# A change to a kernel

A Trainium2 kernel in Tile. Each change is traced through the code before it is run; then its result is given, and at the end why.

## The inputs

From the reference program:

~~~python
D_MODEL = 1024
BATCH = 1
SEQ = 1024
DEPTH = 1
PLE_DIM = 256
NORM_EPS = 1e-6
S5_WIDTH = 512
S5_GROUP = 16
S5_GROUPS = S5_WIDTH // S5_GROUP
S5_STATE = 64
S5_DT_MIN = 1e-3
S5_DT_MAX = 1e-1
LRU_WIDTH = 1280
LRU_HEADS = 10
LRU_HEAD_DIM = LRU_WIDTH // LRU_HEADS
LRU_C = 8.0
CONV_WIDTH = 4
IN_SPLITS = (
    S5_WIDTH,
    2 * S5_WIDTH,
    2 * S5_WIDTH + LRU_WIDTH,
    2 * S5_WIDTH + 2 * LRU_WIDTH,
    2 * S5_WIDTH + 2 * LRU_WIDTH + D_MODEL,
)
IN_COLS = 2 * S5_WIDTH + 2 * LRU_WIDTH + 2 * D_MODEL
kernel_name = 'hybrid_s5_rglru_gated_parallel'
~~~

The reference program's inputs, by name, type and shape:

~~~text
x: float32 [1, 1024, 1024]
p: float32 [1, 1, 1024, 256]
g_pre: float32 [1, 1024]
w_in: float32 [1, 1024, 5632]
s5_a_re: float32 [1, 32, 64]
s5_a_im: float32 [1, 32, 64]
s5_log_dt: float32 [1, 32]
s5_b_re: float32 [1, 32, 64, 16]
s5_b_im: float32 [1, 32, 64, 16]
s5_c_re: float32 [1, 32, 16, 64]
s5_c_im: float32 [1, 32, 16, 64]
s5_d: float32 [1, 512]
w_glu: float32 [1, 512, 1024]
w_bs: float32 [1, 512, 1024]
conv_w: float32 [1, 4, 1280]
conv_b: float32 [1, 1280]
lru_w_a: float32 [1, 10, 128, 128]
lru_b_a: float32 [1, 1280]
lru_w_x: float32 [1, 10, 128, 128]
lru_b_x: float32 [1, 1280]
lru_lambda: float32 [1, 1280]
w_bl: float32 [1, 1280, 1024]
w_out: float32 [1, 1024, 1024]
g_post: float32 [1, 1024]
w_ple: float32 [1, 256, 1024]
w_ple_gate: float32 [1, 1024, 1024]
~~~

## The kernel

This version passes the check below. Parts that the changes do not touch are left out, as marked.

~~~python
import math
from contextlib import ExitStack
import concourse.bass as bass
import concourse.tile as tile
from concourse import mybir
from concourse._compat import with_exitstack
from concourse.masks import make_identity
F32 = mybir.dt.float32
F32R = mybir.dt.float32r
I32 = mybir.dt.int32
AF = mybir.ActivationFunctionType
ALU = mybir.AluOpType
PSUM = bass.MemoryType.PSUM
DRAM = bass.MemoryType.DRAM
P = 128
NT = 1024
HT = 512
ND = 8
NS = 4
NL = 10
EPS = 1e-6
MAGIC = 12582912.0
LOG2E = 1.4426950408889634
LN2_HI = 0.693359375
LN2_LO = -2.12194440e-4
TWO_PI = (6.28125, 0.0019340515136718750, 1.2552365660667419e-06, -4.6957524e-10)
# ... lines 27 to 33 stand in the diff
        first = len(blocks)
        blocks.extend(names)
        return (first, len(names))
    def cut(c):
        for o in range(0, c[1], 4):
            quads.append(("plain", c, o, min(4, c[1] - o)))
    def col(name, m, ks):
        return [(name, k, m) for k in ks]
# ... lines 42 to 66 stand in the diff
                pairs("w_glu", [(4 + j, j) for j in js], NS)
        if d == 0:
            for ks in (range(0, 4), range(4, 8), range(8, 10)):
                plain(col("w_bl", 0, ks) + col("w_bl", 1, ks))
        elif d > 1:
            for ks in (range(0, 8), range(8, 10)):
                plain(col("w_bl", d, ks))
    for d in range(0, ND, 4):
        pairs("w_bs", [(d, d + 1), (d + 2, d + 3)], NS)
    def outs(m, ks):
        cut(chunk(col("w_out", m, ks) + col("w_out", m + 2, ks)))
# ... lines 78 to 80 left out
    for m in range(0, ND, 2):
        c0, c1 = (chunk(col("w_out", m + i, range(ND))) for i in range(2))
        quads.extend((part, c0, c1, 4) for part in ("O2", "S3", "S1", "O4" if m else "S4"))
    for m, ks in ((1, hi), (5, hi), (4, hi)):
        outs(m, ks)
    cs = [chunk(col("w_ple_gate", m, range(ND))) for m in range(ND)]
    for h in range(2):
        if not h:
            for ks in (lo, hi):
                cut(chunk(col("w_ple_gate", 0, ks) + col("w_ple_gate", 1, ks)))
        for c in cs[0 if h else 2:]:
# ... lines 92 to 98 stand in the diff
    def __init__(self, ctx, tc, src):
        self.nc = tc.nc
        self.src = src
        self.rawp = ctx.enter_context(tc.tile_pool(name="wraw", bufs=self.RAW))
        self.tmp = ctx.enter_context(tc.tile_pool(name="wtmp", bufs=1))
        self.ring = ctx.enter_context(tc.tile_pool(name="wring", bufs=self.RING))
        self.raws = {}
        self.live = [[], []]
        self.loads = 0
        self.fetched = 0
        self.ready = []
        self.done = []
# ... lines 111 to 113 left out
    def load(self, c):
        if c[1] == 2:
            t = self.tmp.tile([P, 2 * P], F32, tag="rawg", name=f"wraw{self.loads}")
        else:
            t = self.rawp.tile([P, 8 * P], F32, tag="raw", name=f"wraw{self.loads}")
        self.loads += 1
        self.nc.sync.dma_start(t[:, :c[1] * P], self.src[:, c[0] * P:(c[0] + c[1]) * P])
        return t
    def fetch(self, upto):
        while self.fetched <= min(upto, len(QUADS) - 1):
            q = QUADS[self.fetched]
            need = 2 if q[0] in FIRST else 1 if q[0] == "plain" and q[2] == 0 else 0
            small = need == 1 and q[1][1] == 2
# ... lines 127 to 139 stand in the diff
        while len(self.ready) <= min(upto, len(QUADS) - 1):
            i = len(self.ready)
            self.fetch(i)
            q = QUADS[i]
            s = self.sums
            if q[0] == "O2" and len(self.done) < i:
                return
            def add(name, a, b, op, into=None):
                if into is None:
                    s[name] = self.tmp.tile([P, HT], F32, tag=name, name=f"w{name}_{i}")
                else:
                    s[name] = s[into]
# ... lines 152 to 161 stand in the diff
                add("S1", "A21", "A22", ALU.add)
                add("S2", "S1", "A11", ALU.subtract)
            if q[0] in ("S4", "O4"):
                add("S4", "A12", "S2", ALU.subtract, "S2")
            if q[0] == "S3":
                add("S3", "A11", "A21", ALU.subtract, "A21")
            self.ready.append((s[q[0].replace("O", "S")], 4))
    def make(self, upto):
        nc = self.nc
        while len(self.done) <= min(upto, len(QUADS) - 1):
            i = len(self.done)
            self.sum(i)
            src, n = self.ready[i]
# ... lines 175 to 177 left out
            nc.scalar.activation(hi, src, AF.Copy)
            self.owed.append((i, lo, src, hi))
            self.done.append(t)
    def lows(self, upto):
        while self.owed and self.owed[0][0] <= upto:
            _, lo, src, hi = self.owed.pop(0)
            self.nc.vector.tensor_tensor(lo, src, hi.bitcast(F32), ALU.subtract)
    def next(self):
        self.make(self.pos)
        self.lows(self.pos)
        t = self.done[self.pos]
        n = QUADS[self.pos][3]
        self.pos += 1
        return [(t[:, 0, b, :], t[:, 1, b, :]) for b in range(n)]
    def ahead(self, held=1):
        n = self.pos + self.RING - 1 - held
        self.make(n)
        self.lows(n - 1)
        self.fetch(n + 8)
        self.sum(n + 2)
@with_exitstack
def tile_hybrid_trunk(
    ctx: ExitStack,
    tc: tile.TileContext,
    x: bass.AP,
    p: bass.AP,
    w: bass.AP,
    cpar: bass.AP,
    spar: bass.AP,
    out: bass.AP,
):
    nc = tc.nc
# ... lines 210 to 217 stand in the diff
    def page(i, name, dt=F32R):
        return page_pool[i].tile([P, 2 * NT], dt, tag=f"pg{i}", name=name)
    ple_d = dram.tile([ND, P, NT], F32, name="ple_d")
    sgl_d = dram.tile([ND, P, NT], F32, name="sgl_d")
# ... lines 222 to 228 stand in the diff
        t = const.tile(shape, dt, name=name)
        if value is not None:
            V.memset(t, value)
        return t
    ones = cst([P, P], "ones", 1.0)
    ident = cst([P, P], "ident")
    make_identity(nc, ident)
    halfpi = cst([P, 1], "halfpi", math.pi / 2)
    cp_t = cst([P, sum(n for _, n in CPAR)], "cp_t")
    sp8 = cst([P, NL], "sp8")
    nsp8 = cst([P, NL], "nsp8")
# ... lines 240 to 244 left out
    gpre, gpost, conv_w, conv_b, b_a, b_x = (
        cp[n] for n in ("g_pre", "g_post", "conv_w", "conv_b", "b_a", "b_x"))
    HALF = [slice(0, HT), slice(HT, NT)]
    def split(hi, lo, src, eng=None):
        S.activation(hi, src, AF.Copy)
        (eng or V).tensor_tensor(lo, src, hi.bitcast(F32), ALU.subtract)
    def three(ps, wb, xb, start, stop, more=False):
        (wh, wl), (xh, xl) = wb, xb
        T.matmul(ps, wh, xh, start=start, stop=False, skip_group_check=more)
        T.matmul(ps, wh, xl, start=False, stop=False, skip_group_check=more)
# ... lines 255 to 260 stand in the diff
            if next(g, bg) is bg:
                bg.remove(g)
    def drain():
        while bg:
            tick()
    def plain(nk, rhs, name, halves=(0, 1), wblocks=None):
        ps = {h: bank(f"ps_{name}_{h}") for h in halves}
        k = 0
        while k < nk:
            if wblocks is None:
                W.ahead()
            for wb in (wblocks or W.next()):
                for h in halves:
                    three(ps[h], wb, rhs(k, h), k == 0, k == nk - 1)
                k += 1
# ... lines 276 to 283 stand in the diff
                wb += W.next()
            n = len(wb) // 2
            for k in range(k0, k0 + n):
                pre(k)
                if k % 2 == 0:
                    W.ahead(2)
                for t in range(2):
                    for h in range(2):
# ... lines 292 to 298 stand in the diff
            q = W.next()
            for i in rng:
                for k in range(kh):
                    three(banks[i], q[i * kh + k], ops[op](k), start and k == 0, k == kh - 1, not start)
            tick()
        def banks(n):
# ... lines 305 to 312 stand in the diff
        ys = banks("Y")
        run("T2", ys, True)
        for i in rng:
            V.tensor_tensor(u2[i], u2[i], ys[i], ALU.add)
        post()
        run("B21", xs, False)
        for i in rng:
# ... lines 320 to 327 stand in the diff
            for i in rng:
                V.tensor_tensor(c22[i], c22[i] if n else u2[i], bs[i], ALU.add)
                if n:
                    done(i, "22", c22[i])
            post()
        for n, (_, bs, which, op) in enumerate(mid):
            run(op, bs, False)
            for i in rng:
                c = dest(i, which)
                c = u2[i] if n and c is None else c
                V.tensor_tensor(c, u2[i], bs[i], ALU.add)
                done(i, which, c)
            post()
    def build_ops(q, ops, lo_eng):
        q11, q12, q21, q22 = q
        split(*ops["B11"], q11, lo_eng())
        split(*ops["B22"], q22, lo_eng())
        yield
        V.tensor_tensor(q11, q12, q11, ALU.subtract)
        V.tensor_tensor(q12, q22, q12, ALU.subtract)
        V.tensor_tensor(q22, q22, q11, ALU.subtract)
        split(*ops["T2"], q22, lo_eng())
        yield
        split(*ops["B21"], q21, lo_eng())
        V.tensor_tensor(q21, q21, q22, ALU.subtract)
        split(*ops["T3"], q12, lo_eng())
        yield
        split(*ops["T1"], q11, lo_eng())
        split(*ops["T4"], q21, lo_eng())
        yield
    def tok_rstd(v, ssq, n, name, res, diag):
        nch = n // P
        ps = px.tile([P, HT], F32, tag="px", name=f"pst_{name}")
# ... lines 361 to 365 left out
        V.tensor_scalar(var, ps[:, :nch], 1.0 / (ND * P), EPS, ALU.mult, ALU.add)
        S.activation(sd, var, AF.Sqrt)
# ... lines 368 to 373 left out
        for h in range(n // HT):
            pb = px.tile([P, HT], F32, tag="px", name=f"psb_{name}_{h}")
# ... lines 376 to 382 left out
            res.append(pb)
        yield
    def pexp(take, src, n):
        x0, kf, q, e, m1 = (take(n) for _ in range(5))
# ... lines 387 to 391 left out
        V.tensor_scalar(kf, kf, MAGIC, None, ALU.subtract)
# ... lines 393 to 407 left out
        V.tensor_scalar(q, sc, 0.5, None, ALU.subtract)
# ... lines 409 to 415 left out
    def weave(*gens):
        gens = list(gens)
        while gens:
            for g in list(gens):
                if next(g, weave) is weave:
                    gens.remove(g)
            yield
# ... lines 423 to 430 stand in the diff
    prob = pctx.enter_context(tc.tile_pool(name="prob", bufs=1))
    pro = pctx.enter_context(tc.tile_pool(name="pro", bufs=1))
    x_half = [pool.tile([P, 4, NT], F32, name=f"xt{i}") for i, pool in enumerate((pro, prob))]
    def xt(k, s=slice(0, NT)):
        return x_half[k // 4][:, k % 4, s]
    def two_rows(i, name, dt=F32):
        return page(i, name, dt).rearrange("p (k n) -> p k n", k=2)
    sdp = two_rows(9, "sdp")
    ssq = sdp[:, 0]
    pf, p_hi, p_lo = two_rows(12, "pf"), two_rows(3, "p_hi", F32R), two_rows(6, "p_lo", F32R)
    sqs = [two_rows(i, f"sqs{i}") for i in (0, 1)]
    ple_sb = [two_rows(i, f"ple_sb{i}") for i in (4, 5, 13, 2)]
    scratch = page(8, "scratch", F32)
    NPAR = sum(n for _, n in SPAR)
    NPT = NPAR - 2048
    pt = scratch[:, :NPT]
    braw = page(7, "braw", F32)
    ET = mybir.EngineType
    ctx.enter_context(tc.manual_schedule(engines={ET.PE, ET.DVE, ET.Activation, ET.Pool}))
# ... lines 450 to 461 left out
    def load_x(ks):
        for k in ks:
            nc.sync.dma_start(xt(k), x[k * P:(k + 1) * P, :])
    W.fetch(0)
    for k in range(2):
        for h in range(2):
            nc.sync.dma_start(pf[:, k, HALF[h]], p[k * P:(k + 1) * P, HALF[h]])
    nc.sync.dma_start(cp_t, cpar)
    nc.sync.dma_start(pt, spar[:, :NPT])
    W.fetch(1)
    load_x(range(0, 3))
    W.fetch(2)
# ... lines 474 to 489 left out
    def s5_params():
# ... lines 491 to 503 left out
        ex1, _ = yield from pexp(take, ex_in, 58)
# ... lines 505 to 547 left out
        kq, sn, cs, cosm = (take(160) for _ in range(4))
# ... lines 549 to 553 left out
        S.activation(sn, ph, AF.Sin, scale=0.5)
        S.activation(cs, ph, AF.Sin, scale=-0.5, bias=halfpi)
# ... lines 556 to 598 left out
        def wide(t, sign):
            if sign:
                s_ = take(32)
                G.tensor_tensor(s_, t, sgn.to_broadcast([P, 32]), ALU.mult)
                t = s_
            return t.unsqueeze(2).to_broadcast([P, 32, 16])
        b1, b2, bt = (g32(braw[:, 512 * j:512 * j + 512]) for j in range(3))
        yield
        zrb, zis = wide(zr, False), wide(zi, True)
        G.tensor_tensor(bb_1, b1, zrb, ALU.mult)
        G.tensor_tensor(bt, b2, zis, ALU.mult)
        G.tensor_tensor(bb_1, bb_1, bt, ALU.subtract)
        yield
        zib, zrs = wide(zi, False), wide(zr, True)
# ... lines 613 to 617 left out
    def prep_steps(n):
        for _ in range(n):
            next(prep, None)
    def prep_exp(n):
        for _ in range(n):
            if not seen:
                seen.extend(["exp"] * (next(prep) == "exp"))
    def prep_until(mark):
        while next(prep, mark) != mark:
            pass
    prep_exp(24)
    def square(k):
        sq = sqs[k % 2][:, k // 2 % 2] if k else ssq
        if k == 1:
            G.tensor_tensor(sq, xt(k), xt(k), ALU.mult)
        else:
            S.activation(sq, xt(k), AF.Square)
        if k:
            for h in range(2) if k == ND - 1 else (slice(None),):
                s = HALF[h] if k == ND - 1 else h
                V.tensor_tensor(ssq[:, s], ssq[:, s], sq[:, s], ALU.add)
                if k < 7:
                    prep_exp(3)
    rb = []
    stats = tok_rstd(pro.tile([P, 4 * ND], F32, name="rs_pre"), ssq, NT, "pre", rb, sdp[:, 1])
    squares = {0: (0,), 1: (1, 2), 2: (3,), 3: (4, 5), 4: (6, 7)}
    for m in range(ND):
        if m % 2 == 0:
            wb = W.next()
# ... lines 647 to 661 stand in the diff
        if m == 3:
            W.fetch(11)
    for _ in stats:
        pass
    hq = {n: [quarter(page(i0 + j, f"h{n}{j}")) for j in range(2)]
          for n, i0 in (("B11", 0), ("B21", 4), ("B12", 10), ("B22", 12))}
    def hplain(k, h):
        hi, lo = hq[f"B{1 + k // 4}{1 + h}"]
        return hi[:, k % 4, :], lo[:, k % 4, :]
    def h_hi(k):
        for h in range(2):
            xs = xt(k, HALF[h])
            V.scalar_tensor_tensor(xs, xs, gpre[:, k:k + 1], rb[h], ALU.mult, ALU.mult)
            S.activation(hplain(k, h)[0], xs, AF.Copy)
    def h_build(k):
        if k == 0:
            h_hi(0)
        elif 0 < k < ND - 1:
            h_hi(k + 1)
        for h in range(2):
            hi, lo = hplain(k, h)
            (G if k in ((4, 7), (0, 2, 3, 4))[h] else V).tensor_tensor(lo, xt(k, HALF[h]), hi.bitcast(F32), ALU.subtract)
        if k <= 0:
            h_hi(k + 1)
        if k == ND - 1:
            prep_until("den")
    def u_out(m, ps, tile):
        for h in range(2):
            up = tile(h).rearrange("p (j k) -> p j k", j=8)
            S.activation(up.rearrange("p j k -> p k j"), ps[h].rearrange("p (k j) -> p k j", j=8), AF.Copy)
# ... lines 692 to 734 stand in the diff
    cc = wk.tile([P, 2, 512], F32, tag="cc", name="cc")
    nc.sync.dma_start(cc, spar[:, NPT + 1024:].rearrange("p (r n) -> p r n", r=2))
    c_1, c_2 = (g32(cc[:, i]) for i in range(2))
    cosv = cosp[:, 32:].rearrange("p (m i) -> p m i", m=8)
    sinv = sinp[:, 32:].rearrange("p (m i) -> p m i", m=8)
    s5 = {}
    def s5_table(hb):
        i0 = 2 * hb
        tt = wk.tile([P, 2, 2, P], F32, tag="tt", name=f"tt{hb}", bufs=2)
        s5["tt", hb] = tt
        sb = wk.tile([P, 2, 2, 64], F32, tag="sb", name=f"sb{hb}")
        V.memset(tt[:, 0, :, 0:1], 1.0)
        V.memset(tt[:, 1, :, 0:1], 0.0)
        for m in range(7):
            n = 1 << m
            er = cosv[:, m + 1, i0:i0 + 2].unsqueeze(1).unsqueeze(3).to_broadcast([P, 2, 2, n])
            ei = sinv[:, m + 1, i0:i0 + 2].unsqueeze(1).unsqueeze(3).to_broadcast([P, 2, 2, n])
            src = tt[:, :, :, 0:n]
            dst = tt[:, :, :, n:2 * n]
            V.tensor_tensor(dst, src, er, ALU.mult)
            V.tensor_tensor(sb[:, :, :, :n], src, ei, ALU.mult)
            V.tensor_tensor(dst[:, 0], dst[:, 0], sb[:, 1, :, :n], ALU.subtract)
            V.tensor_tensor(dst[:, 1], dst[:, 1], sb[:, 0, :, :n], ALU.add)
# ... lines 758 to 761 left out
    def s5_out_weights(hb):
        if hb == 0:
            G.tensor_tensor(cc[:, 0], cc[:, 0], sgn.to_broadcast([P, 512]), ALU.mult)
        ca = wk.tile([P, 4, 9, 16], F32, tag="ca", name=f"ca{hb}", bufs=2)
# ... lines 766 to 771 left out
        G.tensor_tensor(ca, ca, t9, ALU.subtract)
    def s5_main(hb, table, before):
        b, i0, g0 = hb // 2, 2 * hb, 4 * (hb % 2)
        ta = wk.tile([P, 2, 2, P], F32, tag="ta", name=f"ta{hb}")
# ... lines 776 to 796 left out
        ps = px.tile([P, HT], F32, tag="px", name=f"pwin{hb}")
# ... lines 798 to 803 left out
        ps = px.tile([P, HT], F32, tag="px", name=f"pkt{hb}")
# ... lines 805 to 812 left out
        pin = px.tile([P, 2, 2, P], F32, tag="px", name=f"pin{hb}")
# ... lines 814 to 818 left out
        for g2 in range(2):
            for r in range(2):
                S.activation(pq[64 * g2:64 * g2 + 64, r], pin[64 * r:64 * r + 64, :, g2, :], AF.Copy)
# ... lines 822 to 824 left out
        V.tensor_tensor(ta, pq, cosb, ALU.mult)
        V.tensor_tensor(tb, pq, sinb, ALU.mult)
        V.tensor_tensor(q[:, 0], ta[:, 0], tb[:, 1], ALU.add)
        V.tensor_tensor(q[:, 1], ta[:, 1], tb[:, 0], ALU.subtract)
# ... lines 829 to 834 left out
        next(table, None)
        e = P - 1
        V.tensor_tensor(ta, q, cosb, ALU.mult)
# ... lines 838 to 840 left out
        for g2 in range(2):
            s = slice(64 * g2, 64 * g2 + 64)
            V.tensor_tensor(q[:64, :, g2, 1:], ta[s, 0, :, :e], tb[s, 1, :, :e], ALU.subtract)
            V.tensor_tensor(q[64:, :, g2, 1:], ta[s, 1, :, :e], tb[s, 0, :, :e], ALU.add)
        next(table, None)
        yield
        def finish():
            for _ in table:
                pass
            ysb = wk.tile([P, 4, P], F32, tag="ysb", name=f"ysb{hb}")
            ps = px.tile([P, HT], F32, tag="px", name=f"py{hb}")
# ... lines 852 to 856 left out
            S.activation(ysb.rearrange("p g k -> p (g k)"), ps, AF.Gelu_apprx_tanh)
            nc.sync.dma_start(y_d[b][:, :, g0:g0 + 4].rearrange("j c g k -> (j c) g k"), ysb)
        return finish
    def s5_all():
        yield from s5_table(0)
        s5_out_weights(0)
        before = lambda: None
        for hb in range(8):
# ... lines 865 to 968 stand in the diff
        return t, {n: (lambda k, v=v: (v[:, 0, k, :], v[:, 1, k, :])) for n, v in t.items()}
    gops = {}
    gel = []
    def gel_load():
        for i in range(2):
            gel.append(page(i, f"gel{i}", F32).rearrange("p (k j c) -> p k j c", k=2, j=8))
# ... lines 975 to 1026 stand in the diff
              for a in range(4)]
        yield from build_ops(
            gq, {n: [v[:, s].rearrange("p k (c j) -> p k c j", j=8) for s in range(2)] for n, v in gt.items()},
            iter((G, G, V, V, G, V, V)).__next__)
    def ylr(k, h):
        return yl[k][:, 0, HALF[h]], yl[k][:, 1, HALF[h]]
    def bl(ds):
        gs = {}
        for d in ds:
            for h in range(2):
                gs[d, h] = h2.tile([P, HT], F32, tag=f"g{d % 2}{h}", name=f"blg{d}{h}")
                nc.sync.dma_start(gs[d, h], sgl_d[d][:, HALF[h]])
        ps = two(NL, ylr, "bl") if len(ds) > 1 else [plain(NL, ylr, f"bl{ds[0]}")]
        for t, d in enumerate(ds):
            for h in range(2):
                V.tensor_tensor(gs[d, h], gs[d, h], ps[t][h], ALU.mult)
                nc.sync.dma_start(ms_d[d][:, HALF[h]], gs[d, h])
    bg.append(gel_build())
    bl((0, 1))
    bl((2,))
    drain()
    ysf = [page(i, f"ysf{i}", F32).rearrange("p (k n) -> p k n", k=2) for i in range(2)]
    for js, kk in (((0, 2), 0), ((1, 3), 1)):
        for i in range(2):
            nc.sync.dma_start(ysf[i][:, kk, :], sil_d[js[i]])
    et = quarter(page(11, "et", F32))
    ec = [h2.tile([P, HT], F32, tag=f"g0{i}", name=f"ec{i}") for i in range(2)]
    def glu(kk):
        def dest(i, which):
            return {"12": None, "22": ec[i], "21": et[:, 2 + i, :]}[which]
        def done(i, which, v):
            y = ysf[i][:, kk, HALF[int(which[1]) - 1]]
            if which[0] == "1":
                t = et[:, 2 + i, :]
                S.activation(t, v, AF.Sigmoid)
                V.tensor_tensor(y, y, t, ALU.mult)
            if which == "21":
                V.tensor_tensor(y, y, v, ALU.mult)
            elif which == "12":
                V.tensor_tensor(y, y, ec[i], ALU.mult)
        strassen(gops, 2, 2, [et[:, i, :] for i in range(2)], f"E{kk}", dest, done)
    glu(0)
    glu(1)
# ... lines 1070 to 1077 stand in the diff
    bg.append(ys_build())
    for d in range(3, ND):
        bl((d,))
    drain()
    mpg = ((7, 8, 12, 13), (14, 15, 16, 17))
    def quads8(idx, name):
        t = [[quarter(page(idx[2 * s + q], f"{name}{s}{q}")) for q in range(2)] for s in range(2)]
        return lambda s, k: t[s][k // 4][:, k % 4, :]
    mg = {q: quarter(page(i, f"mg{q}", F32)) for q, i in ((11, 3), (21, 4), (12, 5), (22, 6))}
    mop = {}
    def op(name, i):
        mop[name] = [quarter(page(i + s, f"m{name}{s}")) for s in range(2)]
    def lagged(lo, src, hi, eng=None, copy=False):
        if copy:
            V.tensor_copy(hi, src)
        else:
            S.activation(hi, src, AF.Copy)
        late.append((eng or V, lo, src, hi))
        flush(1)
    def flush(n=0):
        while len(late) > n:
            eng, lo, src, hi = late.pop(0)
            eng.tensor_tensor(lo, src, hi.bitcast(F32), ALU.subtract)
    def op_split(name, k, src, copy=False):
        lagged(mop[name][1][:, k, :], src, mop[name][0][:, k, :], V, copy)
    op("B11", 7)
    op("B21", 9)
    gsp = [quarter(page(i, f"gsp{i}", F32)) for i in (0, 11)]
    mlp = quarter(page(1, "mlp", F32))
    ftp = quarter(page(2, "ftp", F32))
    slot = [0, 0]
    todo, late, mls = [], [], []
    def prefetch():
        while len(mls) < min(len(todo), 3):
            _, _, row, h = todo[len(mls)]
            slot[1] += 1
            ml = mlp[:, slot[1] % 4, :]
            nc.sync.dma_start(ml, ms_d[row][:, HALF[h]])
            mls.append(ml)
    def merge(n):
        for _ in range(min(n, len(todo))):
            g, v, row, h = todo.pop(0)
            ml = mls.pop(0)
# ... lines 1121 to 1128 left out
    for d in range(0, ND, 4):
        def dest(i, which, d=d):
            return None if which == "12" else ftp[:, 2 * int(which[1]) - 2 + i, :]
        def done(i, which, v, d=d):
            row, h = d + 2 * i + int(which[0]) - 1, int(which[1]) - 1
            n = slot[0] = slot[0] + 1
            g = gsp[n // 4 % 2][:, n % 4, :]
            nc.sync.dma_start(g, sgs_d[row][:, HALF[h]])
            if which == "11":
                V.tensor_tensor(g, g, v, ALU.mult)
                v = None
            todo.append((g, v, row, h))
            prefetch()
        u2 = [h2.tile([P, HT], F32, tag=f"g{d // 4}{i}", name=f"Fu{i}{d}") for i in range(2)]
# ... lines 1143 to 1146 left out
    def out_ops():
        merge(len(todo))
        yield
        tmp = quarter(page(1, "mtmp", F32))
        op("T2", 12)
        op("T3", 14)
        for k in range(4):
            q11, q12, q22 = (mg[q][:, k, :] for q in (11, 12, 22))
# ... lines 1155 to 1185 left out
    sq = [h2.tile([P, HT], F32, tag=f"g{i}0", name=f"sq{i}") for i in range(2)]
# ... lines 1187 to 1208 left out
        for k, wb in enumerate(W.next()):
            three(ps, wb, (hi[:, k, :], lo[:, k, :]), start and k == 0, k == 3, not start)
        tick()
    xs = [bank(f"oX{p}") for p in range(4)]
# ... lines 1213 to 1224 left out
        ps = bank(f"oY{p_}")
# ... lines 1226 to 1229 left out
        ps = bank(f"oZ{p_}")
        product(ps, "T3", True)
        V.tensor_tensor(c21, u, ps, ALU.add)
        ps = bank(f"oW{p_}")
# ... lines 1234 to 1237 left out
        ps = bank(f"oV{p_}")
# ... lines 1239 to 1241 left out
    drain()
# ... lines 1243 to 1256 left out
        for _ in st:
# ... lines 1258 to 1268 left out
    def gate_half(h, hl):
        def rhs(k, _):
            return hl(0, k), hl(1, k)
# ... lines 1272 to 1281 left out
        for m in range(ND):
            pl = plp[:, m % 4, :]
            nc.sync.dma_start(pl, ple_d[m][:, HALF[h]])
            sb = sbp[:, m % 4, :]
# ... lines 1286 to 1295 left out
            for c in range(2):
                cs = slice(c * HT // 2, (c + 1) * HT // 2)
# ... lines 1298 to 1303 left out
    for name, row in (("T4", 1), ("T4", 3), ("T4", 5), ("T4", 7), ("B21", 4), ("B21", 6)):
        c, ps = mixt(row, 0), bank(f"oV{row}")
# ... lines 1306 to 1309 left out
    drain()
    bg.append(post_half(0))
    gate_half(1, x1hl[1])
    drain()
    gate_half(0, x1hl[0])
def kernel(**inputs):
# ... lines 1316 to 1329 left out
    def stacked(re, im):
        def rows(t):
            return t.transpose(1, 0, 2).reshape(64, 512)
# ... lines 1333 to 1358 left out
    aps = [
        nc.dram_tensor(n, t.shape, mybir.dt.from_np(t.dtype), kind="ExternalInput").ap()
        for n, t in arrays.items()
    ]
    aps.append(nc.dram_tensor("out_t", (NT, NT), F32, kind="ExternalOutput").ap())
# ... lines 1364 to 1367 left out
~~~

## The check

Each version is built for the chip and then run in the instruction-level simulator with its race detector on. The run must end, and the outputs must be finite and agree with the reference within bounds. A version can fail by a data race, a semaphore race, a deadlock, NaN or inf, wrong values, a read of memory that it has not written, or a refusal by the build. The simulator fills memory that was never written with NaN and refuses most reads of bytes that still belong to an earlier tile. Tile gives a tile its slot at its first write; tiles of one tag take their slots in the order in which the code first writes them, while other ready work may be reordered; a deadlock over slots is found when the kernel is built.

## Change 1, to the kernel above

~~~diff
--- before.py
+++ after.py
@@ -27,7 +27,6 @@
 CPAR = (("g_pre", 8), ("g_post", 8), ("lam", 10), ("b_a", 10), ("b_x", 10), ("conv_b", 10), ("conv_w", 40))
 SPAR = (("a_re", 48), ("a_im", 48), ("log_dt", 48), ("d_skip", 32), ("b", 1024), ("c", 1024))
 PARTS = ("A11", "S2", "A12", "S3", "S1", "A22", "S4")
-PARTS_EARLY_12 = ("A11", "S2", "A12", "S1", "S3", "S4", "A22")
 def weight_plan():
     blocks, quads = [], []
     def chunk(names):
@@ -42,25 +41,31 @@
     def plain(names):
         for o in range(0, len(names), 8):
             cut(chunk(names[o:o + 8]))
-    def pairs(name, rows, nk, gates=None, parts=PARTS):
+    def pairs(name, rows, nk, parts=PARTS):
         h = nk // 2
         lo, hi = range(h), range(h, nk)
         c0 = chunk([b for ks in (lo, hi) for r in rows for b in col(name, r[0], ks)])
         c1 = chunk([b for ks in (lo, hi) for r in rows for b in col(name, r[1], ks)])
-        for n, part in enumerate(parts):
+        for part in parts:
             quads.append((part, c0, c1, 4))
-            if n == 0 and gates is not None:
-                plain([("w_a", gates, 0), ("w_x", gates, 0)])
     for m in range(0, ND, 2):
         plain(col("w_ple", m, range(2)) + col("w_ple", m + 1, range(2)))
     for m in range(0, NS, 2):
         for ks in (range(4), range(4, ND)):
             plain(col("w_in", m, ks) + col("w_in", m + 1, ks))
-    for m in (36, 38, 40, 42, 28, 30, 32, 34, 4):
-        pairs("w_in", [(m, m + 1)], ND)
+    for m in (*range(36, 44), *range(28, 36), 4, 5):
+        plain(col("w_in", m, range(ND)))
+    def gated(m, head):
+        c = chunk(col("w_in", m, range(ND)))
+        quads.append(("plain", c, 0, 4))
+        if head >= 0:
+            plain([("w_a", head, 0), ("w_x", head, 0)])
+        quads.append(("plain", c, 4, 4))
     for m in range(NL):
-        pairs("w_in", [(8 + m, 18 + m)], ND, m - 1 if m else None, PARTS_EARLY_12)
-    pairs("w_in", [(6, 7)], ND, NL - 1)
+        gated(8 + m, m - 1)
+        plain(col("w_in", 18 + m, range(ND)))
+    gated(6, NL - 1)
+    plain(col("w_in", 7, range(ND)))
     for d in range(ND):
         if d == 3:
             for js in ((0, 2), (1, 3)):
@@ -92,7 +97,16 @@
             cut(c)
     return blocks, quads
 BLOCKS, QUADS = weight_plan()
-FIRST = {"A11": 6, "O2": 3}
+FIRST = ("A11", "O2")
+def chunk_users():
+    last, begun = {}, {}
+    for i, q in enumerate(QUADS):
+        for c in q[1:2] if q[0] == "plain" else q[1:3]:
+            if q[0] in FIRST or q[0] == "plain" and q[2] == 0:
+                begun[c] = i
+            last[begun[c], c] = i
+    return last
+LAST = chunk_users()
 class Weights:
     RING = 6
     RAW = 4
@@ -127,13 +141,9 @@
             live = self.live[small] = [i for i in self.live[small] if i >= len(self.done) - len(self.owed)]
             if need + len(live) > (1 if small else self.RAW):
                 return
-            if need:
-                last = self.fetched + (FIRST[q[0]] if need == 2 else 1 if q[1][1] > 4 else 0)
-                last += q[0] == "A11" and self.fetched + 1 < len(QUADS) and QUADS[self.fetched + 1][0] == "plain"
-                live += [last] * need
-                self.raws[self.fetched] = [self.load(c) for c in q[1:1 + need]]
-            elif q[0] == "plain":
-                self.raws[self.fetched] = self.raws[self.fetched - 1]
+            for c in q[1:1 + need]:
+                live.append(LAST[self.fetched, c])
+                self.raws[c] = self.load(c)
             self.fetched += 1
     def sum(self, upto):
         G = self.nc.gpsimd
@@ -152,10 +162,10 @@
                 G.tensor_tensor(s[name], s[a], s[b], op)
             if q[0] == "plain":
                 _, c, o, n = q
-                self.ready.append((self.raws[i][0][:, o * P:(o + n) * P], n))
+                self.ready.append((self.raws[c][:, o * P:(o + n) * P], n))
                 continue
             if q[0] in FIRST:
-                r0, r1 = self.raws[i]
+                r0, r1 = (self.raws[c] for c in q[1:3])
                 s.update(A11=r0[:, :HT], A12=r0[:, HT:], A21=r1[:, :HT], A22=r1[:, HT:])
             if q[0] in ("S2", "O2"):
                 self.lows(i)
@@ -210,8 +220,9 @@
     V, S, G, T = nc.vector, nc.scalar, nc.gpsimd, nc.tensor
     const = ctx.enter_context(tc.tile_pool(name="const", bufs=1))
     dram = ctx.enter_context(tc.tile_pool(name="dram", bufs=1, space=DRAM))
-    pp = ctx.enter_context(tc.tile_pool(name="pp", bufs=6, space=PSUM))
     px = ctx.enter_context(tc.tile_pool(name="px", bufs=2, space=PSUM))
+    wide_ctx = ExitStack()
+    pw2 = wide_ctx.enter_context(tc.tile_pool(name="pw2", bufs=3, space=PSUM))
     W = Weights(ctx, tc, w)
     pages = ctx.enter_context(tc.tile_pool(name="pages", bufs=1))
     page_pool = {i: pages for i in range(14)}
@@ -222,7 +233,7 @@
     sgs_d = dram.tile([ND, P, NT], F32, name="sgs_d")
     sil_d = dram.tile([NS, P, NT], F32, name="sil_d")
     ms_d = dram.tile([ND, P, NT], F32, name="ms_d")
-    yl_d = dram.tile([NL, P, NT], F32, name="yl_d")
+    yl_d = dram.tile([P, NT], F32, name="yl_d")
     u_d = dram.tile([NS, 8, 16, 8, P], F32, name="u_d")
     y_d = dram.tile([NS, 8, 16, 8, P], F32, name="y_d")
     def cst(shape, name, value=None, dt=F32):
@@ -255,6 +266,8 @@
         T.matmul(ps, wl, xh, start=False, stop=stop, skip_group_check=more)
     def bank(name):
         return pp.tile([P, HT], F32, tag="pp", name=name)
+    def wide(name):
+        return pw2.tile([P, NT], F32, tag="pw2", name=name)
     bg = []
     def tick():
         for g in list(bg):
@@ -276,8 +289,9 @@
             if wblocks is None:
                 tick()
         return ps
-    def two(nk, rhs, name, pre=lambda k: None):
-        ps = [[bank(f"ps_{name}{t}_{h}") for h in range(2)] for t in range(2)]
+    def two(nk, rhs, name, pre=lambda k: None, ps=None):
+        if ps is None:
+            ps = [[bank(f"ps_{name}{t}_{h}") for h in range(2)] for t in range(2)]
         for k0 in range(0, nk, 4):
             wb = W.next()
             if k0 + 4 <= nk:
@@ -292,7 +306,19 @@
                         three(ps[t][h], wb[t * n + k - k0], rhs(k, h), k == 0, k == nk - 1)
                 tick()
         return ps
-    def strassen(ops, kh, npr, pool, name, dest, done, early_12=False, post=lambda: None):
+    def rows(rhs, name, between=lambda: None):
+        ps = wide(f"ps_{name}")
+        for q in range(2):
+            W.ahead()
+            for b, wb in enumerate(W.next()):
+                for h in range(2):
+                    three(ps[:, HALF[h]], wb, rhs(4 * q + b, h), q + b == 0, q * b == 3)
+                if b % 2:
+                    tick()
+            if q == 0:
+                between()
+        return ps
+    def strassen(ops, kh, npr, u2, name, dest, done, post=lambda: None):
         rng = range(npr)
         def run(op, banks, start):
             W.ahead()
@@ -305,8 +331,6 @@
             return [bank(f"{name}{n}{i}") for i in rng]
         xs = banks("X")
         run("B11", xs, True)
-        u2 = pool if isinstance(pool, list) else [
-            pool.tile([P, HT], F32, tag=f"u2{i}", name=f"{name}u2{i}", bufs=1) for i in rng]
         for i in rng:
             S.activation(u2[i], xs[i], AF.Copy)
         post()
@@ -320,8 +344,6 @@
             done(i, "11", xs[i])
         post()
         mid = [("T3", banks("Z"), "21", "T4"), ("T1", banks("W"), "12", "B22")]
-        if early_12:
-            mid.reverse()
         c22 = [dest(i, "22") for i in rng]
         for n, (op, bs, _, _) in enumerate(mid):
             run(op, bs, True)
@@ -423,8 +445,6 @@
     def quarter(t):
         return t.rearrange("p (k n) -> p k n", n=HT)
     tc.swap_default_side()
-    u2x = ExitStack()
-    u2p = u2x.enter_context(tc.tile_pool(name="u2p", bufs=1))
     s5x = ExitStack()
     sk = s5x.enter_context(tc.tile_pool(name="sk", bufs=1))
     pctx = ExitStack()
@@ -647,15 +667,16 @@
         if m == 7:
             prep_exp(100)
             next(stats)
-        ps = plain(2, lambda k, h: (p_hi[:, k, HALF[h]], p_lo[:, k, HALF[h]]), f"ple{m}",
-                   wblocks=wb[2 * (m % 2):2 * (m % 2) + 2])
+        ps = wide(f"ps_ple{m}")
+        for k in range(2):
+            for h in range(2):
+                three(ps[:, HALF[h]], wb[2 * (m % 2) + k], (p_hi[:, k, HALF[h]], p_lo[:, k, HALF[h]]), k == 0, k == 1)
         for k in squares.get(m, ()):
             square(k)
         if m == 7:
             next(stats)
         sb = ple_sb[m // 2][:, m % 2]
-        for h in range(2):
-            S.activation(sb[:, HALF[h]], ps[h], AF.Copy)
+        S.activation(sb, ps, AF.Copy)
         nc.sync.dma_start(ple_d[m], sb)
         if m in (2, 3, 5, 6):
             W.make({2: 2, 3: 3, 5: 5, 6: 7}[m])
@@ -692,43 +713,21 @@
             nc.sync.dma_start(
                 u_d[m].rearrange("g c j k -> (g c) j k")[:, :, 64 * h:64 * h + 64], up)
     ups = quarter(page(9, "ups", F32))
-    for t, ps in enumerate(two(ND, hplain, "u0", h_build)):
+    def pair_of(name):
+        return [[t[:, HALF[h]] for h in range(2)] for t in (wide(f"ps_{name}{i}") for i in range(2))]
+    for t, ps in enumerate(two(ND, hplain, "u0", h_build, pair_of("u0"))):
         u_out(t, ps, lambda h: ups[:, 2 * t + h, :])
-    def t_sum(k):
-        q11, q12, q21, q22 = (xt(4 * (a // 2) + k, HALF[a % 2]) for a in range(4))
-        V.tensor_tensor(q11, q12, q11, ALU.subtract)
-        V.tensor_tensor(q12, q22, q12, ALU.subtract)
-        V.tensor_tensor(q22, q22, q11, ALU.subtract)
-        V.tensor_tensor(q21, q21, q22, ALU.subtract)
-    def t_split(n, i0, a):
-        hops[n] = [quarter(page(i0 + j, f"h{n}{j}")) for j in range(2)]
-        for k in range(4):
-            split(hops[n][0][:, k, :], hops[n][1][:, k, :], xt(4 * (a // 2) + k, HALF[a % 2]))
-    def t_build():
-        t_sum(0)
-        t_sum(1)
-        yield
-        prep_steps(2)
-        t_sum(2)
-        t_sum(3)
-        yield
-        prep_steps(2)
-        t_split("T2", 2, 3)
+    def prep_rest():
+        for _ in range(2):
+            yield
+            prep_steps(2)
         yield
         for _ in prep:
             pass
-        yield
-        t_split("T4", 10, 2)
-        yield
-        t_split("T3", 6, 1)
-        yield
-        t_split("T1", 8, 0)
-    hops = {n: hq[n] for n in ("B11", "B21", "B22")}
-    bg.append(t_build())
-    u2, u3 = two(ND, hplain, "u2")
+    bg.append(prep_rest())
+    u2, u3 = two(ND, hplain, "u2", ps=pair_of("u2"))
     u_out(2, u2, lambda h: pro.tile([P, HT], F32, tag=f"up{h}", name=f"up{h}"))
     drain()
-    hop = {n: (lambda k, t=t: (t[0][:, k, :], t[1][:, k, :])) for n, t in hops.items()}
     pctx.close()
     ev = s5x.enter_context(tc.tile_pool(name="ev", bufs=2))
     wk = s5x.enter_context(tc.tile_pool(name="wk", bufs=1))
@@ -865,104 +864,95 @@
             before = yield from s5_main(hb, s5_table(hb + 1) if hb < 7 else iter(()), before)
         yield
         before()
+    def light(wm, dst, silu, tile, between=lambda: None):
+        ps = rows(hplain, f"L{wm}", between)
+        t = tile(f"sg_{wm}")
+        S.activation(t, ps, AF.Sigmoid)
+        if silu:
+            V.tensor_tensor(t, t, ps, ALU.mult)
+        nc.sync.dma_start(dst, t)
     def ev_tile(name):
-        return ev.tile([P, HT], F32, tag="c", name=name, bufs=4)
-    def light(wm, m, dst, silu, pool, tmp):
-        def dest(i, which):
-            return tmp(f"c{which}_{wm}")
-        def done(i, which, c):
-            row, h = m + int(which[0]) - 1, int(which[1]) - 1
-            t = c
-            if which == "11" or silu:
-                t = tmp(f"sg{which}_{wm}")
-            S.activation(t, c, AF.Sigmoid)
-            if silu:
-                V.tensor_tensor(t, t, c, ALU.mult)
-            nc.sync.dma_start(dst[row][:, HALF[h]], t)
-        strassen(hop, 4, 1, u2p, f"L{wm}", dest, done)
+        return ev.tile([P, NT], F32, tag="c", name=name)
     def u_last():
-        u_out(3, u3, lambda h: ev_tile(f"up3{h}"))
+        up = ev_tile("up3")
+        u_out(3, u3, lambda h: up[:, HALF[h]])
         yield
     bg.append(u_last())
     bg.append(s5_all())
-    for m in range(0, ND, 2):
-        light(36 + m, m, sgl_d, False, ev, ev_tile)
-    for m in range(0, ND, 2):
-        light(28 + m, m, sgs_d, False, ev, ev_tile)
-    light(4, 0, sil_d, True, ev, ev_tile)
+    for m in range(ND):
+        light(36 + m, sgl_d[m], False, ev_tile)
+    for m in range(ND):
+        light(28 + m, sgs_d[m], False, ev_tile)
+    for m in range(2):
+        light(4 + m, sil_d[m], True, ev_tile)
     drain()
     s5x.close()
     lctx = ExitStack()
     l1 = lctx.enter_context(tc.tile_pool(name="l1", bufs=1))
-    def lru_pair(m):
-        xp = l1.tile([P, NT + 3], F32, tag="xp", name=f"xp{m}")
+    yl_home = {m: i for m, i in enumerate((2, 3, 6, 7, 8, 9, 4, 5, 10, 11))}
+    yl, yl_raw = {}, {}
+    def yl_page(m):
+        t = page(yl_home[m], f"yl{m}", F32).rearrange("p (s n) -> p s n", s=2)
+        yl[m] = t.bitcast(F32R)
+        return t
+    def lru_head(m):
+        w_ = [conv_w[:, 4 * m + j:4 * m + j + 1] for j in range(4)]
         c = l1.tile([P, NT], F32, tag="c", name=f"c{m}", bufs=2)
         g = l1.tile([P, NT], F32, tag="g", name=f"g{m}", bufs=2)
-        w_ = [conv_w[:, 4 * m + j:4 * m + j + 1] for j in range(4)]
-        def taps(h, js):
-            cs = c[:, HALF[h]]
-            for j in js:
-                xs = xp[:, h * HT + j:h * HT + j + HT]
-                if j == 3:
-                    V.tensor_scalar(cs, xs, w_[3], conv_b[:, m:m + 1], ALU.mult, ALU.add)
-                else:
-                    V.scalar_tensor_tensor(cs, xs, w_[j], cs, ALU.mult, ALU.add)
-        def dest(i, which):
-            if which == "12":
-                return xp[:, 3 + HT:]
-            return g[:, HALF[int(which[1]) - 1]]
-        def done(i, which, v):
-            if which == "11":
-                V.memset(xp[:, 0:3], 0.0)
-                S.activation(xp[:, 3:3 + HT], v, AF.Copy)
-                bg.append(lru_rest(m, taps, c, g))
-            elif which == "12":
-                taps(1, (3, 0, 1, 2))
-        strassen(hop, 4, 1, u2p, f"R{m}", dest, done, True)
-    def lru_rest(m, taps, c, g):
-        taps(0, (3, 0))
-        yield
-        taps(0, (1, 2))
-        yield
-        chl = [l1.tile([P, 2, HT], F32R, tag=f"chl{h}", name=f"chl{m}{h}") for h in range(2)]
-        split(chl[0][:, 0], chl[0][:, 1], c[:, HALF[0]])
-        yield
-        yield
-        r = l1.tile([P, NT], F32, tag="r", name=f"r{m}")
-        i = l1.tile([P, NT], F32, tag="i", name=f"i{m}")
-        wb = W.next()
-        def gates(h):
-            for t, b, bias in ((r, wb[0], b_a), (i, wb[1], b_x)):
-                ps = px.tile([P, HT], F32, tag="px", name=f"pg{m}{h}")
-                three(ps, b, (chl[h][:, 0], chl[h][:, 1]), True, True)
-                S.activation(t[:, HALF[h]], ps, AF.Sigmoid, bias=bias[:, m:m + 1])
-        gates(0)
-        V.tensor_copy(chl[1][:, 0], c[:, HALF[1]])
-        V.tensor_tensor(chl[1][:, 1], c[:, HALF[1]], chl[1][:, 0], ALU.subtract)
-        yield
-        ta = l1.tile([P, NT], F32, tag="ta", name=f"lta{m}")
-        sq = l1.tile([P, NT], F32, tag="sq", name=f"sq{m}")
-        gates(1)
-        S.activation(sq, g, AF.Sigmoid)
-        yield
-        S.activation(ta, r, AF.Tanh, scale=sp8[:, m:m + 1])
-        V.tensor_tensor(i, i, c, ALU.mult)
-        V.tensor_tensor(g, g, sq, ALU.mult)
-        yield
-        S.activation(r, r, AF.Exp, scale=nsp8[:, m:m + 1])
-        yield
-        S.activation(sq, r, AF.Square)
-        yield
-        V.scalar_tensor_tensor(ta, sq, 1.0, ta, ALU.add, ALU.mult)
-        S.activation(ta, ta, AF.Sqrt)
-        V.tensor_tensor(i, i, ta, ALU.mult)
-        V.tensor_tensor_scan(sq, r, i, 0.0, ALU.mult, ALU.add)
-        for _ in range(3 if m < NL - 1 else 1):
-            yield
-        V.tensor_tensor(g, sq, g, ALU.mult)
-        nc.sync.dma_start(yl_d[m], g)
+        r, i, ta, sq = (l1.tile([P, NT], F32, tag=n, name=f"{n}{m}") for n in ("r", "i", "ta", "sq"))
+        chl = l1.tile([P, 2, NT], F32R, tag="chl", name=f"chl{m}")
+        def conv(ps):
+            S.activation(c, ps, AF.Identity, scale=w_[3], bias=conv_b[:, m:m + 1])
+            for d in (1, 2, 3):
+                V.scalar_tensor_tensor(c[:, d:], ps[:, :NT - d], w_[3 - d], c[:, d:], ALU.mult, ALU.add)
+        def early():
+            yield
+            for h in range(2):
+                split(chl[:, 0, HALF[h]], chl[:, 1, HALF[h]], c[:, HALF[h]])
+        def gate(ps):
+            S.activation(sq, ps, AF.Sigmoid)
+            V.tensor_tensor(g, sq, ps, ALU.mult)
+        def gates():
+            wb = W.next()
+            for h in range(2):
+                for t, b, bias in ((r, wb[0], b_a), (i, wb[1], b_x)):
+                    ps = px.tile([P, HT], F32, tag="px", name=f"pg{m}{h}")
+                    three(ps, b, (chl[:, 0, HALF[h]], chl[:, 1, HALF[h]]), True, True)
+                    S.activation(t[:, HALF[h]], ps, AF.Sigmoid, bias=bias[:, m:m + 1])
+            bg.append(late())
+        def late():
+            S.activation(ta, r, AF.Tanh, scale=sp8[:, m:m + 1])
+            V.tensor_tensor(i, i, c, ALU.mult)
+            yield
+            S.activation(r, r, AF.Exp, scale=nsp8[:, m:m + 1])
+            S.activation(sq, r, AF.Square)
+            yield
+            V.scalar_tensor_tensor(ta, sq, 1.0, ta, ALU.add, ALU.mult)
+            S.activation(ta, ta, AF.Sqrt)
+            yield
+            V.tensor_tensor(i, i, ta, ALU.mult)
+            V.tensor_tensor_scan(sq, r, i, 0.0, ALU.mult, ALU.add)
+            yield
+            if m < 6:
+                t = yl_page(m)
+                V.tensor_tensor(t[:, 1], sq, g, ALU.mult)
+                S.activation(yl[m][:, 0], t[:, 1], AF.Copy)
+                yield
+                V.tensor_tensor(yl[m][:, 1], t[:, 1], t[:, 0], ALU.subtract)
+            else:
+                t = g if m > 7 else l1.tile([P, NT], F32, tag=f"yr{m}", name=f"yr{m}")
+                V.tensor_tensor(t, sq, g, ALU.mult)
+                yl_raw[m] = t
+                if m == NL - 1:
+                    nc.sync.dma_start(yl_d, t)
+        return conv, early, gate, gates
+    between = lambda: None
     for m in range(NL):
-        lru_pair(m)
+        conv, early, gate, gates = lru_head(m)
+        conv(rows(hplain, f"rx{m}", between))
+        bg.append(early())
+        gate(rows(hplain, f"rg{m}"))
+        between = gates
     def op_pages(names, idx):
         t = {n: page(i, f"{names}{n}").rearrange("p (s k n) -> p s k n", s=2, k=2)
              for n, i in zip(("B11", "T2", "B21", "T3", "T1", "T4", "B22"), idx)}
@@ -975,52 +965,26 @@
         for b in range(NS):
             for g in range(8):
                 nc.sync.dma_start(gel[b // 2][16 * g:16 * g + 16, b % 2], y_d[b][:, :, g].rearrange("j c k -> c j k"))
-    yl = [None] * NL
-    def yl_page(m):
-        t = page(2 + m, f"yl{m}", F32).rearrange("p (s n) -> p s n", s=2)
-        nc.sync.dma_start(t[:, 1], yl_d[m])
-        yl[m] = t.bitcast(F32R)
-        return t
-    def yl_split(m, t):
-        if m in (2, 3, 6, 8):
-            S.activation(yl[m][:, 0], t[:, 1], AF.Copy)
+    def l1_tile(tag):
+        return lambda name: l1.tile([P, NT], F32, tag=tag, name=name)
+    light(6, sil_d[2], True, l1_tile("r"), between)
+    light(7, sil_d[3], True, l1_tile("i"))
+    drain()
+    gel_load()
+    for m in range(6, NL):
+        t = yl_page(m)
+        if m % 2:
+            V.tensor_copy(yl[m][:, 0], yl_raw[m])
         else:
-            V.tensor_copy(yl[m][:, 0], t[:, 1])
-        (G if m in (2, 3, 6, 9) else V).tensor_tensor(yl[m][:, 1], t[:, 1], t[:, 0], ALU.subtract)
-    def yl_make():
-        ts = []
-        for pages_, splits in ((0, 0), (2, 0), (4, 0), (6, 0), (8, 2), (9, 3), (10, 4), (10, 7), (10, 8), (10, 10)):
-            while len(ts) < pages_:
-                ts.append(yl_page(len(ts)))
-            if splits == 4:
-                gel_load()
-            while yl_done[0] < splits:
-                yl_split(yl_done[0], ts[yl_done[0]])
-                yl_done[0] += 1
-            yield
-    yl_done = [0]
-    ylg = yl_make()
-    bg.append(ylg)
-    spare = []
-    for tag, nb in (("xp", 1), ("c", 2)):
-        t = l1.tile([P, NT + 3 if tag == "xp" else NT], F32, tag=tag, name=f"spare_{tag}", bufs=nb)
-        spare += [t[:, HALF[0]], t[:, HALF[1]]]
-    def spare_tile(name):
-        spare.append(spare.pop(0))
-        return spare[-1]
-    light(6, 2, sil_d, True, l1, spare_tile)
-    for gen in [g for g in bg if g is not ylg]:
-        for _ in gen:
-            pass
-        bg.remove(gen)
+            S.activation(yl[m][:, 0], yl_raw[m], AF.Copy)
+        V.tensor_tensor(yl[m][:, 1], yl_raw[m], t[:, 0], ALU.subtract)
     lctx.close()
-    u2x.close()
+    wide_ctx.close()
+    pp = ctx.enter_context(tc.tile_pool(name="pp", bufs=6, space=PSUM))
     rp = ctx.enter_context(tc.tile_pool(name="rp", bufs=1))
     page_pool.update({i: rp for i in (14, 15, 16, 17, 18)})
     h2 = ctx.enter_context(tc.tile_pool(name="h2", bufs=1))
     def gel_build():
-        while ylg in bg:
-            yield
         gt, gop = op_pages("ge", range(12, 19))
         gops.update(gop)
         gq = [gel[a // 2][:, :, :, 64 * (a % 2):64 * (a % 2) + 64].rearrange("p k j c -> p k c j")
@@ -1070,8 +1034,10 @@
     yt, yop = op_pages("ys", range(12, 19))
     def ys_build():
         t = yl_page(NL - 1)
-        yield
-        yl_split(NL - 1, t)
+        nc.sync.dma_start(t[:, 1], yl_d)
+        yield
+        V.tensor_copy(yl[NL - 1][:, 0], t[:, 1])
+        V.tensor_tensor(yl[NL - 1][:, 1], t[:, 1], t[:, 0], ALU.subtract)
         for kk in range(2):
             yield from build_ops([ysf[a // 2][:, kk, HALF[a % 2]] for a in range(4)],
                                  {n: [v[:, s, kk, :] for s in range(2)] for n, v in yt.items()}, lambda: V)
~~~

### Trace

1. Hunks in order.
- `PARTS_EARLY_12` and `gates` go; `w_in` becomes plain chunks, and `gated` puts a 2-block chunk between two quads.
- `FIRST` becomes a tuple; `LAST` gives each chunk's last quad; `raws` is keyed by chunk in `fetch` and `sum`.
- PSUM: `pw2` (3 tiles of [P, NT]) replaces `pp` until `wide_ctx.close()`.
- `yl_d` shrinks to one [P, NT] tile.
- New `wide` and `rows`; `two` takes `ps`; `strassen` takes a list `u2`; `u2p` goes.
- The ple, u0 and u2 products use `wide`; `prep_rest` replaces `t_build`.
- `light` uses `rows`; `ev` tag `c` becomes 2 × [P, NT].
- `lru_head` uses `l1` tags c, g (2 slots) and r, i, ta, sq, chl, yr6, yr7 (1 slot); `yl` sits on pages 2, 3, 6, 7, 8, 9, 4, 5, 10, 11.
- `light(6)` and `light(7)` borrow tags r and i; yl6 to yl9 are split after `drain()`.
- `ys_build` reloads `yl_d` into page 11.

2. PSUM. `px` takes 2 banks and `pw2` 3 × 2, total 8 of 8; later `px` 2 plus `pp` 6. Each matmul writes `ps[:, HALF[h]]`, 512 fp32, one bank. In `rows`, start is `q + b == 0` (k = 0) and stop is `q * b == 3` (k = 7). The halves lie in different banks, so one start does not clear the other's bits. Does a printed call reach `bank` before `pp` exists? The ple loop uses `wide` and both early `two` calls pass `ps`, so none does. The second `wide(t, sign)` is local to `s5_params`.

3. `pw2` slots. u0 takes two tiles, read by `u_out` before the u2 product. u2 takes the third slot and u3 a freed one. `u_out(2, ...)` frees u2. Row L36 has free slots, and `u_last` reads u3 at that row's first tick. Three slots suffice.

4. Weights. Head m consumes quad (c, 0), then `gates` of head m−1 calls `W.next()` inside `between`, then quad (c, 4). Head 0 has no small chunk and an empty `between`; `gated(6, 9)` pairs with `light(6, ..., between)`. For head 1 with first quad i, `LAST[i, c] = i + 2` and the small chunk's is i + 1. A gate chunk used twice resets `begun[c]`, 16 quads later, while `RAW = 4` bounds the prefetch to four chunks. So `raws[c]` is consumed before it is replaced.

5. SBUF. `l1` holds c 8192, g 8192, r/i/ta/sq 16384, chl 8192 and yr6/yr7 8192: 49152 bytes. After `lctx.close()` the unchanged `rp` (5 × 8192) and `h2` (g00, g01, g10, g11, 4 × 2048) also hold 49152 bytes over the same resident pools. `l1` needs no more than that.

6. New operands. `conv` reads `ps` once on ScalarE and three times on VectorE, each with one PSUM input. Tap d uses `w_[3 - d]` on `ps[:, :NT - d]` into `c[:, d:]`, matching the old padded taps, where `w_[j]` met x[n + j − 3]. No GpSimd instruction touches `ps`. Both engines read one tile, so Tile orders same-bank pairs.

7. Ticks for heads 0 to 8. `rows` ticks at b = 1 and 3, four times a row. `late(m)` is appended after q = 0 of rx{m+1}.
- rx{m+1}, tick 3: Tanh, `i * c`. Tick 4: Exp, Square into `sq`.
- rg{m+1}, tick 1: Sqrt. Tick 2: `i * ta` and the scan, the last read of r and i; `early` writes chl{m+1}, whose predecessor `gates(m)` has read.
- Tick 3: `sq * g`, last read of sq{m}. Tick 4: the low split, for m < 6.
- Then `gate(m+1)` first writes sq{m+1}, and r, i and ta of head m+1 are written one row later.
Each one-slot tag is fully read before the next first write is issued. g8 and g9 keep both g slots to the end, and g7 was copied out to yr7.

8. Pages. Pages 2, 3, 6, 7, 8, 9 hold prologue data; the old `t_split` overwrote 2, 3 and 6 to 9 earlier than this version does. `hq` occupies 0, 1, 4, 5, 10 to 13. Pages 4, 5, 10, 11 and `gel` on 0, 1 are written after `light(7)`, the last printed `hplain` reader. For m ≥ 6, `t[:, 0]` is written by the copy before the subtract reads it, and `yl_raw[9]` is set by `drain()` at the latest. `yl_d` is stored in `late(9)` and loaded in `ys_build`, after `et` has used page 11.

9. Head 9. Is r9 free when `light(6, sil_d[2], True, l1_tile("r"), between)` writes? `gates(9)` runs after q = 0 and only two ticks remain in that row: Tanh, then Exp and Square. `light` then issues `S.activation(t, ps, AF.Sigmoid)` into `sg_6`, tag r, one slot, followed by `V.tensor_tensor(t, t, ps, ALU.mult)`. The last reader of r9, `V.tensor_tensor_scan(sq, r, i, ...)`, is issued only at tick 2 of row L7. In step 7 a second row separated these points; here it is missing.

10. The chain. The Sigmoid needs r9's slot. The slot needs the scan. The scan needs `i * ta`, which needs `S.activation(ta, ta, AF.Sqrt)`, issued at tick 1 of L7, behind the Sigmoid on ScalarE. On VectorE the `t * ps` multiply waits on the Sigmoid and stands ahead of the scan. `tc.manual_schedule(engines={ET.PE, ET.DVE, ET.Activation, ET.Pool})` is entered on `ctx`, so it is still open here. The Trainium skill's page "PSUM — Partial Sum Buffer" states that the ScalarE and VectorE queues are strict FIFO, so in the written order both engines block for ever. The body of `manual_schedule` is not printed; only a reordering that lifts the Sqrt and the scan above the Sigmoid would break the cycle.

11. `light(7)` with tag i writes after four ticks of L7, past the scan at tick 2, so this borrow is sound. Lines 1143 to 1146, with the last `strassen` call, are left out.

12. Weighing. Banks, space, weight order, pages and heads 0 to 8 close on printed lines. The one fault is the cycle over the single r slot between `sg_6` and r9, which holds on every run once ScalarE and VectorE keep the written order. The forecast is a slot deadlock found when the kernel is built; a pass would need the schedule to reorder those two engines.

Verdict before the run: it deadlocks (chance of passing: 13 in 100).

### Result

The version deadlocked.

~~~text
DeadlockException: Deadlock detected!
Tile wraw68_4987 (needed by I-4988, InstDMACopy from kernel.py::134) is waiting for a slot of tag 'rawg' of pool 'wtmp' (bufs=1); all of that tag's slots are held by wraw62_4462.
Tile wraw63_4636 (needed by I-4637, InstDMACopy from kernel.py::134) is waiting for a slot of tag 'raw' of pool 'wraw' (bufs=4); all of that tag's slots are held by wraw58_4213, wraw59_4304, wraw60_4377, wraw61_4460.
Tile sg_6_4492 (needed by I-4493, InstActivation from kernel.py::870) is waiting for a slot of tag 'r' of pool 'l1' (bufs=1); all of that tag's slots are held by r9_4245.
Tile ysf0_4890 (needed by I-4892, InstDMACopy from kernel.py::1015) is waiting for a slot of tag 'pg0' of pool 'pages' (bufs=1); all of that tag's slots are held by gel0_4561.
If the tiles on a line above must be live at the same time, raise bufs= for their tag or give some of them another tag.
  line 1330, in kernel: with tile.TileContext(nc) as tc:
~~~

## Trying a fix

Steps 9 and 10 found this fault. The line for sg_6_4492 in tag r of pool l1, bufs=1, held by r9_4245, is that cycle. The waits of wraw68_4987, wraw63_4636 and ysf0_4890 are likely its consequences. The repair must give sg_6 a slot whose readers are all issued earlier: that of c8.

~~~diff
--- before.py
+++ after.py
@@ -968,5 +968,5 @@
     def l1_tile(tag):
         return lambda name: l1.tile([P, NT], F32, tag=tag, name=name)
-    light(6, sil_d[2], True, l1_tile("r"), between)
+    light(6, sil_d[2], True, lambda name: l1.tile([P, NT], F32, tag="c", name=name, bufs=2), between)
     light(7, sil_d[3], True, l1_tile("i"))
     drain()
~~~

Tag c has two slots. The last read of c8 is its `i * c` multiply, issued in row rx9, so sg_6 can take that slot while c9 stays live; r9 then lives until the scan in row L7. Shape and bufs match the tag, so no space is added. The tag i borrow of sg_7 comes after that scan. The risk is a fault in the later weight, page or left-out code that this deadlock hid. Chance of passing: 77 in 100.

The patched version was refused by the build.

~~~text
DOES NOT COMPILE: [INTERNAL_ERROR] [NCC_INLA001] Unhandled exception with message: === BIR verification failed ===
Reason: Instruction output is consumed by FP32r matmult I-4640 but is not rounded to FP32r
Instruction: I-3054
Opcode: TensorTensor
Instruction Source: (TensorTensor: I-3054)Source Kernel "kernel:"File "kernel.py",line 938
Output index: 0
Argument AP:
Access Pattern: [[2048,128],[1,1024]]
Offset: 1024
Memory Location: {yl0_3053}@SB<0,137888>(128x8192)#Internal DebugInfo: <yl0_3053||[128, 2048]>
[cut]
~~~

### A second try, on top of the first

The first fault is gone: the version now builds past the slots, and one it hid shows. I-3054, a TensorTensor at line 938, writes 1024 elements from offset 1024 of yl0_3053; FP32r matmult I-4640 reads that output, which is not rounded. Offset 1024 is `t[:, 1]`, and the line is `V.tensor_tensor(t[:, 1], sq, g, ALU.mult)`, which the change added. The later low split overwrites those bytes rounded, yet the build still objects. The old kernel filled `t[:, 1]` by DMA, and `ys_build` still does. The message is cut after its first frames. Every compute write to a `yl` page must be F32R, so the product for m < 6 belongs in `g`, as for m > 7. The printed splits for m >= 6 already write only F32R.

~~~diff
--- before.py
+++ after.py
@@ -936,8 +936,8 @@
             if m < 6:
                 t = yl_page(m)
-                V.tensor_tensor(t[:, 1], sq, g, ALU.mult)
-                S.activation(yl[m][:, 0], t[:, 1], AF.Copy)
+                V.tensor_tensor(g, sq, g, ALU.mult)
+                S.activation(yl[m][:, 0], g, AF.Copy)
                 yield
-                V.tensor_tensor(yl[m][:, 1], t[:, 1], t[:, 0], ALU.subtract)
+                V.tensor_tensor(yl[m][:, 1], g, t[:, 0], ALU.subtract)
             else:
                 t = g if m > 7 else l1.tile([P, NT], F32, tag=f"yr{m}", name=f"yr{m}")
~~~

Both compute writes to yl0 to yl5 now go through the F32R view, and `t[:, 0]` is only read. The values are unchanged. `g` of head m now lives to tick 4 of row rg{m+1}; its slot is next wanted by `gate` of head m+2, a head later, so two slots suffice. No space is added. The risk left is another unrounded output behind the cut message, or a race or wrong value that only the simulator shows. Chance of passing: 84 in 100.

The patched version passed the check.

The last run confirms both patches together under the check; the patched version was not run on a chip. Tag `c` cures the cycle. The second patch keeps the arithmetic and moves an unrounded product out of the page, where the low split had overwritten it anyway, so it meets a build rule rather than changing values. Neither hunk was passed alone. Given up are the borrow of tag `r` and the release of `g` one tick earlier.

## Why change 1 failed

The deciding rule is Tile's: a slot is given at the first write and is free only after the holder's last access. Before the change `light(6, ...)` borrowed tags `xp` and `c` through `spare_tile`, never `r`.

The second fault follows a rule of the build, shown by its message: a TensorTensor output that an FP32r matmul is taken to consume has to be rounded to FP32r. The refusal came although a rounded write to the same bytes follows. The old kernel formed the product in `g` and filled the page by DMA, and its compute writes to the page went through the F32R view.

On a chip. The build stops while the instructions are being ordered, so no program exists and nothing reaches a chip.

The trace in hindsight. Step 9 decided the first fault, with its count of two ticks after `gates(9)` and the scan at tick 2 of row L7. Step 10 gave the cycle, and the result settles its doubt: no reordering lifted the Sqrt and the scan above the Sigmoid. The borrow of tag `i` in step 11 stands in the patched version, which passed. Step 8 followed the pages by their slots and by write and read order; the dtype of each write to a `yl` page was the test to add, and it would have found the second refusal. Step 12 calls the cycle the one fault and says that the pages close on printed lines; the second refusal shows both to be false.

To carry over. When a change lets a new tile borrow a tag whose slots are all held while a background generator still uses the holder whose slot it needs, count the ticks between the holder's last read and the new tile's first write, above all on the last trip of the loop. If the write is issued ahead of that read, or of its inputs, on an engine kept in written order, the slot is never freed. When a buffer feeds FP32r matmuls, check also the dtype of each compute write to it, an intermediate one included.
